# A change to a kernel

A Trainium2 kernel in Tile for eight cores. Each change is traced through the code before it is run; then its result is given, and at the end why.

## The inputs

From the reference program:

~~~python
D_MODEL = 1024
BATCH = 1
SEQ = 2048
DEPTH = 1
MIX_WIDTH = D_MODEL
SB_WIDTH = D_MODEL // 2
SB_HEADS = 8
SB_HEAD_DIM = SB_WIDTH // SB_HEADS
POOL_WIDTH = MIX_WIDTH - SB_WIDTH
POOL_WINDOWS = (2, 4, 8, 16)
POOL_GROUPS = len(POOL_WINDOWS)
POOL_GROUP_DIM = POOL_WIDTH // POOL_GROUPS
IN_WIDTH = 3 * SB_WIDTH + POOL_WIDTH
D_FF = -(-8 * D_MODEL // (3 * 256)) * 256
Q_BLOCK = 128
N_MOD = 6
EPS = 1e-6
kernel_name = "hybrid_stickbreak_pool_block"
_drawn_inputs = setup_float32
def setup_float32(seed: int = 0) -> dict:
    key = jax.random.key(0)
    ks = jax.random.split(key, 16)
    f32 = jnp.float32
    def nrm(k, shape, fan_in):
        return jax.random.normal(k, shape, f32) * fan_in ** -0.5
    def gain(k):
        return 1.0 + 0.05 * jax.random.normal(k, (DEPTH, D_MODEL), f32)
    return {
        "x": jax.random.normal(ks[0], (BATCH, SEQ, D_MODEL), f32),
        "c": jax.random.normal(ks[1], (BATCH, D_MODEL), f32),
        "w_cond": nrm(ks[2], (DEPTH, D_MODEL, N_MOD * D_MODEL), D_MODEL),
        "b_cond": 0.01 * jax.random.normal(ks[3], (DEPTH, N_MOD * D_MODEL), f32),
        "g_mix_pre": gain(ks[4]),
        "g_mix_post": gain(ks[5]),
        "w_in": nrm(ks[6], (DEPTH, D_MODEL, IN_WIDTH), D_MODEL),
        "w_pool": nrm(ks[7], (DEPTH, POOL_GROUPS, POOL_GROUP_DIM, POOL_GROUP_DIM), POOL_GROUP_DIM),
        "pool_scale": 1.0 + 0.1 * jax.random.normal(ks[8], (DEPTH, POOL_WIDTH), f32),
        "w_out": nrm(ks[9], (DEPTH, MIX_WIDTH, D_MODEL), MIX_WIDTH),
        "g_ffn_pre": gain(ks[10]),
        "g_ffn_post": gain(ks[11]),
        "w_gate": nrm(ks[12], (DEPTH, D_MODEL, D_FF), D_MODEL),
        "w_up": nrm(ks[13], (DEPTH, D_MODEL, D_FF), D_MODEL),
        "w_down": nrm(ks[14], (DEPTH, D_FF, D_MODEL), D_FF),
    }
def setup_float32(seed=0):
    import zlib
    import numpy as np
    out = dict(_drawn_inputs(seed))
    spreads = {}
    factors = {'b_cond': 3.724}
    for name, (base, spread) in spreads.items():
        noise = np.random.default_rng([zlib.crc32(name.encode()), seed]).standard_normal(out[name].shape)
        drawn = base * np.exp(spread * noise) if base else spread * noise
        out[name] = __import__('jax').numpy.asarray(drawn.astype(out[name].dtype))
    for name, factor in factors.items():
        out[name] = (out[name] * factor).astype(out[name].dtype)
    return out
def setup_inputs():
    return {k: jnp.asarray(v).astype(jnp.bfloat16) for k, v in setup_float32(0).items()}
~~~

## The kernel

This version passes the check below.

~~~python
import numpy as np
import ml_dtypes
from concourse import mybir
import concourse.bass as bass
from concourse.masks import make_identity
from concourse.libnrt import PhysicalAddress, get_dma_mask_from_physical, logical_to_physical_core_id
A = mybir.AluOpType
F = mybir.ActivationFunctionType
AX = mybir.AxisListType
BF = mybir.dt.bfloat16
F32 = mybir.dt.float32
EPS = 1e-6
WINS = (2, 4, 8, 16)
NFF = 22
NKT = 8
def input_shard_spec():
    eight = ("core_a", "core_b", "hbm")
    return {"w_cond": (None, eight, None), "c": (None, eight)}
def _bands():
    main = np.zeros((8, 2, 128, 4, 128), np.float32)
    halo = np.zeros((8, 3, 128, 4, 128), np.float32)
    j = np.arange(128)
    for r in range(8):
        for c in range(2):
            t = c * 1024 + r * 128 + j
            for g, win in enumerate(WINS):
                cnt = np.minimum(t + 1, win).astype(np.float32)
                for i in range(128):
                    main[r, c, i, g] = np.where((i <= j) & (i > j - win), 1.0 / cnt, 0.0) - (i == j)
                for p in range(16):
                    row = np.where(p - 16 > j - win, 1.0 / cnt, 0.0)
                    if r > 0:
                        halo[r, c, (r - 1) * 16 + p, g] = row
                    elif c == 1:
                        halo[r, 2, 7 * 16 + p, g] = row
    t = np.concatenate([main, halo], axis=1).transpose(0, 2, 1, 3, 4).reshape(1024, 5 * 512)
    return np.ascontiguousarray(t.astype(ml_dtypes.bfloat16))
def kernel(tc, ins, outs):
    with tc.manual_schedule(engines={mybir.EngineType.PE, mybir.EngineType.Activation, mybir.EngineType.DVE, mybir.EngineType.Pool, mybir.EngineType.SP}):
        _body(tc, ins, outs)
def _body(tc, ins, outs):
    nc = tc.nc
    G = [list(range(8))]
    out = outs[0]
    x = ins["x"]
    w_in = ins["w_in"]
    bands_d = nc.inline_tensor(_bands(), name="bands")
    A2A = dict(rearrange="R p S f -> S p R f")
    AG = dict(repeat="R p f -> S p R f")
    HAL = dict(repeat="R p f -> S (R p) f")
    def coll(dsts, srcs, pats):
        with tc.collective(replica_groups=G, shared_outs=dsts, sems=1) as cc:
            yield
            n = 0
            for d, src, pat in zip(dsts, srcs, pats):
                n += cc.remote_dma_broadcast_einops(d, src, remote_sem=cc.sems[0], **pat)
            cc.wait_inc(cc.sems[0], n, acquire=dsts)
        yield
    with tc.sbuf_pool(name="sb", bufs=1) as sb, tc.psum_pool(name="ps", bufs=1) as ps:
        def pd():
            return ps.tile([128, 512], F32, name="d", bufs=2)
        def pg():
            return ps.tile([128, 512], F32, name="g", bufs=2)
        def pz():
            return ps.tile([128, 512], F32, name="z", bufs=2)
        def pt():
            return ps.tile([128, 512], BF, name="t", bufs=1)
        def pat():
            return ps.tile([128, 512], BF, name="avb", tag="av", bufs=1)
        def pa():
            return ps.tile([128, 512], F32, name="av", tag="av", bufs=1)
        regA = sb.tile([128, 22528], BF, name="regA")
        win_t = regA[:, 0:16384].rearrange("p (k f) -> p k f", k=8)
        wc_t = regA[:, 16384:22528]
        wup = regA[:].rearrange("p (k f) -> p k f", k=8)
        wgate_t = sb.tile([128, 22528], BF, name="wgate")
        wgate = wgate_t[:].rearrange("p (k f) -> p k f", k=8)
        wout = sb.tile([128, 8, 1024], BF, name="wout")
        wpool = sb.tile([128, 4, 128], BF, name="wpool")
        xs = sb.tile([128, 2, 1024], BF, name="xs")
        band = sb.tile([128, 5, 4, 128], BF, name="band", tag="bx", bufs=1)
        ident = sb.tile([128, 128], BF, name="ident")
        onesb = sb.tile([128, 128], BF, name="onesb")
        onesf = sb.tile([128, 1], F32, name="onesf")
        nhalf = sb.tile([128, 1], F32, name="nhalf")
        maskb = sb.tile([128, 128], BF, name="maskb")
        ccol = sb.tile([128, 1], BF, name="ccol")
        vrow = sb.tile([128, 128], BF, name="vrow")
        vcol = sb.tile([128, 128], F32, name="vcol")
        rcvs = sb.tile([128, 3072], BF, name="rcvs")
        rcv = [rcvs[:, c * 1536:(c + 1) * 1536].rearrange("p (r f) -> p r f", r=8) for c in range(2)]
        kk = sb.tile([128, 2048], BF, name="kk")
        us = [sb.tile([128, 512], BF, name=f"us{c}") for c in range(2)]
        hal = [sb.tile([128, 512], BF, name=f"hal{c}") for c in range(2)]
        jk = sb.tile([128, 512], BF, name="jk")
        mods = sb.tile([128, 48], F32, name="mods")
        acol = sb.tile([128, 2, 8], F32, name="acol")
        sc = sb.tile([128, 1], BF, name="sc")
        sg0 = sb.tile([128, 1], F32, name="sg0")
        nc.vector.memset(nhalf[:], -0.5)
        nc.scalar.activation(sg0[:], nhalf[:], F.Sigmoid)
        nc.vector.memset(onesb[:], 1.0)
        nc.vector.memset(onesf[:], 1.0)
        nc.vector.memset(vrow[:], 0.0)
        nc.vector.memset(us[0][:], 0.0)
        make_identity(nc, ident[:])
        wrm = pd()
        def warm(n):
            for _ in range(n):
                nc.tensor.matmul(wrm[:], lhsT=onesb[:], rhs=us[0][:], start=True, stop=True)
        warm(10)
        nc.sync.dma_start(out=ccol[:], in_=ins["c"][0, :].rearrange("(p o) -> p o", o=1))
        nc.sync.dma_start(out=wc_t[:, 0:1024], in_=ins["w_cond"][0, :, 0:1024])
        nc.sync.dma_start(out=wc_t[:, 1024:2048], in_=ins["w_cond"][0, :, 1024:2048])
        pid = nc.sync.partition_id()
        nc.sync.dma_start(out=xs[:, 0], in_=x[0, bass.ds(pid * 128, 128), :])
        nc.scalar.dma_start(out=vrow[0:48, :], in_=ins["b_cond"][0, :].rearrange("(r f) -> r f", f=128))
        for i, n in enumerate(("g_mix_pre", "g_mix_post", "g_ffn_pre", "g_ffn_post")):
            nc.scalar.dma_start(out=vrow[48 + 8 * i:56 + 8 * i, :], in_=ins[n][0, :].rearrange("(r f) -> r f", f=128))
        nc.scalar.dma_start(out=vrow[80:84, :], in_=ins["pool_scale"][0, :].rearrange("(r f) -> r f", f=128))
        def load_win(k):
            nc.sync.dma_start(out=win_t[:, k, 0:1536], in_=w_in[0, k * 128:(k + 1) * 128, 0:1536])
        load_win(0)
        def ms_tile():
            return sb.tile([128, 1], F32, name="ms", bufs=4)
        def rstd_a(ms):
            t = sb.tile([128, 1], F32, name="rt", bufs=2)
            if len(ms) == 1:
                nc.vector.tensor_scalar(t[:], ms[0], EPS, None, A.add)
            else:
                nc.vector.tensor_scalar(t[:], ms[0], ms[1], EPS, A.add, A.add)
            return t
        def rstd_b(t):
            r = sb.tile([128, 1], F32, name="rr", bufs=2)
            nc.gpsimd.tensor_tensor(r[:], t[:], nhalf[:], A.pow)
            return r
        def transp8(src_bf, alt=False):
            tps = [ps.tile([128, 512], BF, name="db", tag="d", bufs=2) for _ in range(2)] if alt else [pt(), pat()]
            for k in range(8):
                nc.tensor.transpose(tps[k // 4][:, (k % 4) * 128:(k % 4 + 1) * 128], src_bf[:, k * 128:(k + 1) * 128], ident[:])
            return tps
        def evac_mod(tps, a, sh):
            hT = sb.tile([128, 8, 128], BF, name="hT", bufs=2)
            for k in range(4):
                nc.scalar.activation(hT[:, k], tps[0][:, k * 128:(k + 1) * 128], F.Identity, bias=sh[:, k:k + 1], scale=a[:, k:k + 1])
                j = k + 4
                nc.vector.tensor_scalar(hT[:, j], tps[1][:, k * 128:(k + 1) * 128], a[:, j:j + 1], sh[:, j:j + 1], A.mult, A.add)
            return hT
        nc.scalar.activation(sg0[:], ccol[:], F.Sigmoid)
        nc.vector.tensor_tensor(sc[:], ccol[:], sg0[:], A.mult)
        def mod_mm(lo, hi, tile):
            for j in range(lo, hi):
                nc.tensor.matmul(tile[:, j - lo:j - lo + 1], lhsT=wc_t[:, j * 128:(j + 1) * 128], rhs=sc[:], start=True, stop=True)
        def mod_fin(lo, hi, mg):
            nc.vector.tensor_reduce(mods[:, lo:hi], mg[:].rearrange("p r f -> p f r"), AX.X, A.add)
            nc.vector.tensor_tensor(mods[:, lo:hi], mods[:, lo:hi], vcol[:, lo:hi], A.add)
        pm = pa()
        mod_mm(0, 16, pm)
        warm(4)
        msa = sb.tile([128, 16], F32, name="msa")
        mga = sb.tile([128, 8, 16], F32, name="mga")
        nc.vector.tensor_copy(msa[:], pm[:, 0:16])
        nc.vector.tensor_copy(win_t[:, 1, 0:1], msa[:, 0:1])
        load_win(1)
        nc.sync.dma_start(out=xs[:, 1], in_=x[0, bass.ds(pid * 128 + 1024, 128), :])
        for k in range(2, 8):
            load_win(k)
        def load_u(k):
            nc.sync.dma_start(out=win_t[:, k, 1536:2048], in_=w_in[0, k * 128:(k + 1) * 128, 1536:2048])
        for k in range(8):
            load_u(k)
        xns = []
        def x_chain(c):
            ms = [ms_tile(), ms_tile()]
            for h in range(2):
                nc.scalar.activation(jk[:], xs[:, c, h * 512:(h + 1) * 512], F.Square, scale=1.0 / 32, accum_out=ms[h][:])
            r = rstd_b(rstd_a([ms[0][:], ms[1][:]]))
            xn = sb.tile([128, 1024], BF, name="xn", bufs=1)
            nc.vector.tensor_scalar(xn[:], xs[:, c], r[:], None, A.mult)
            xns.append(xn)
        g0 = coll([mga[:]], [msa[:]], [AG])
        next(g0)
        next(g0)
        x_chain(0)
        for _ in g0:
            pass
        e1src = [[None], [None]]
        e1 = [coll([rcv[c][:]], e1src[c], [A2A]) for c in range(2)]
        next(e1[0])
        vtb = ps.tile([128, 512], BF, name="vtb", tag="g", bufs=2)
        nc.tensor.transpose(vtb[:, 0:128], vrow[:], ident[:])
        nc.vector.tensor_copy(vcol[:], vtb[:, 0:128])
        tp0 = transp8(xns[0])
        warm(3)
        mod_fin(0, 16, mga)
        nc.vector.scalar_tensor_tensor(acol[:, 0], mods[:, 8:16], 1.0, vcol[:, 48:56], A.add, A.mult)
        hT0 = evac_mod(tp0, acol[:, 0], mods[:, 0:8])
        x_chain(1)
        nc.gpsimd.memset(maskb[:], 0.0)
        nc.gpsimd.affine_select(maskb[:], maskb[:], [[-1, 128]], A.is_gt, -1e30, base=0, channel_multiplier=1)
        nc.gpsimd.memset(kk[64:128, :], 0.0)
        NM = 3
        mbuf = [sb.tile([128, 513], F32, name=f"m{i}") for i in range(NM)]
        pbuf = [sb.tile([128, 513], F32, name=f"P{i}") for i in range(4)]
        for i in range(NM):
            nc.vector.memset(mbuf[i][:, 512:513], 1.0)
        def proj_units(c, hT, mk):
            qp, kp = mk(), mk()
            vp = pg()
            for k in range(8):
                for h in range(8):
                    t = (qp, kp)[h // 4]
                    nc.tensor.matmul(t[:, (h % 4) * 128:(h % 4 + 1) * 128], lhsT=win_t[:, k, h * 128:(h + 1) * 128],
                                     rhs=hT[:, k], start=(k == 0 and h % 4 == 0), stop=(k == 7), skip_group_check=True)
                nc.tensor.matmul(vp[:], lhsT=hT[:, k], rhs=win_t[:, k, 1024:1536], start=(k == 0), stop=(k == 7))
                yield
            snd = sb.tile([128, 2048], BF, name="snd", tag="scr", bufs=1)[:, 0:1536].rearrange("p (h f) -> p h f", h=8)
            sv = snd.rearrange("p (a b) f -> p b a f", b=2)
            for b in range(2):
                nc.scalar.copy(sv[0:64, b, :, 0:128], qp[64 * b:64 * b + 64, :].rearrange("p (a t) -> p a t", a=4))
                nc.vector.tensor_copy(sv[64:128, b, :, 0:128], kp[64 * b:64 * b + 64, :].rearrange("p (a t) -> p a t", a=4))
            nc.scalar.copy(snd[:, :, 128:192], vp[:].rearrange("p (h f) -> p h f", h=8))
            if c == 0:
                nc.vector.memset(wc_t[:, 2048:2049], 0.0)
            e1src[c][0] = snd
            if c == 1:
                yield
            for _ in e1[c]:
                pass
            yield
        def copy_k(c):
            nc.vector.tensor_copy(kk[0:64, c * 1024:(c + 1) * 1024].rearrange("p (r t) -> p r t", r=8), rcv[c][64:128, :, 0:128])
        def u_units(c, hT):
            up = pg()
            for k in range(8):
                nc.tensor.matmul(up[:], lhsT=hT[:, k], rhs=win_t[:, k, 1536:2048], start=(k == 0), stop=(k == 7))
                if k % 2 == 1:
                    yield
            nc.scalar.copy(us[c][:], up[:])
            yield
        gg = []
        msb = sb.tile([128, 32], F32, name="msb")
        mgb = sb.tile([128, 8, 32], F32, name="mgb")
        xb = coll([mgb[:], hal[0][:]], [msb[:], us[0][112:128, :]], [AG, HAL])
        yb = coll([hal[1][:]], [us[1][112:128, :]], [HAL])
        def mods_b1():
            pm = pg()
            mod_mm(16, 48, pm)
            yield
            nc.scalar.copy(msb[:], pm[:, 0:32])
            yield
        def mods_b2():
            mod_fin(16, 48, mgb)
            nc.vector.scalar_tensor_tensor(acol[:, 1], mods[:, 32:40], 1.0, vcol[:, 64:72], A.add, A.mult)
            gcs = []
            for i, (mo, go) in enumerate(((16, 56), (40, 72))):
                gc = sb.tile([128, 8], BF, name=f"gc{i}")
                nc.vector.tensor_tensor(gc[:], mods[:, mo:mo + 8], vcol[:, go:go + 8], A.mult)
                gcs.append(gc)
            yield
            for i in range(2):
                g = sb.tile([128, 1024], BF, name=f"gg{i}")
                for h in range(2):
                    gp = pg()
                    for j in range(4):
                        k = h * 4 + j
                        nc.tensor.matmul(gp[:, j * 128:(j + 1) * 128], lhsT=gcs[i][:, k:k + 1].to_broadcast([128, 128]), rhs=ident[:], start=True, stop=True, skip_group_check=True)
                    nc.scalar.copy(g[:, h * 512:(h + 1) * 512], gp[:])
                    if h == 0:
                        yield
                gg.append(g)
                yield
        pieces = []
        for tb in range(16):
            L = (tb + 1) * 128
            top = (L - 1) // 512
            for j in range(top, -1, -1):
                lo, hi = j * 512, min(j * 512 + 512, L)
                pieces.append(dict(tb=tb, lo=lo, n=hi - lo, diag=hi == L, first=j == top, last=j == 0))
        NC0 = sum(p["tb"] < 8 for p in pieces)
        NP = len(pieces)
        avt = {}
        def att_z(q):
            p = pieces[q]
            tb, lo, n = p["tb"], p["lo"], p["n"]
            z = pd() if q < 4 else pz()
            nc.tensor.matmul(z[:, 0:n], lhsT=rcv[tb // 8][:, tb % 8, 0:128], rhs=kk[:, lo:lo + n], start=True, stop=not p["diag"], skip_group_check=True)
            if p["diag"]:
                nc.tensor.matmul(z[:, n - 128:n], lhsT=ident[:], rhs=maskb[:], start=False, stop=True, skip_group_check=True)
            nc.scalar.activation(mbuf[q % NM][:, 512 - n:512], z[:, 0:n], F.Sigmoid, scale=-0.125)
        def att_scan(q):
            p = pieces[q]
            n = p["n"]
            m = mbuf[q % NM]
            P = pbuf[q % 4]
            o = 512 - n
            nc.vector.tensor_tensor_scan(P[:, o:513][:, ::-1], m[:, o:513][:, ::-1], onesf[:].to_broadcast([128, n + 1]),
                                         1.0 if p["first"] else pieces[q - 1]["carry"], A.mult, A.mult)
            p["carry"] = P[:, o:o + 1]
        def att_sub(q):
            p = pieces[q]
            n = p["n"]
            P = pbuf[q % 4]
            o = 512 - n
            p["w"] = w = sb.tile([128, 512], BF, name="w", bufs=5)
            eng = nc.gpsimd
            eng.tensor_tensor(w[:, 0:n], P[:, o + 1:513], P[:, o:512], A.subtract)
        def att_T(q):
            p = pieces[q]
            n = p["n"]
            if q % 2 == 0:
                tp = pt()
            else:
                tag = "g" if q < 20 else "d"
                tp = ps.tile([128, 512], BF, name="tq", tag=tag, bufs=2)
            for b in range(n // 128):
                nc.tensor.transpose(tp[:, b * 128:(b + 1) * 128], p["w"][:, b * 128:(b + 1) * 128], ident[:])
            p["wT"] = wT = sb.tile([128, 512], BF, name="wT", bufs=3)
            nc.scalar.copy(wT[:, 0:n], tp[:, 0:n])
        def att_av(q):
            p = pieces[q]
            tb, lo, n = p["tb"], p["lo"], p["n"]
            c, i = tb // 8, tb % 8
            if c not in avt:
                avt[c] = pa()
            for b in range(n // 128):
                sblk = lo // 128 + b
                nc.tensor.matmul(avt[c][:, i * 64:(i + 1) * 64], lhsT=p["wT"][:, b * 128:(b + 1) * 128],
                                 rhs=rcv[sblk // 8][:, sblk % 8, 128:192],
                                 start=(p["first"] and b == 0), stop=(p["last"] and b == n // 128 - 1), skip_group_check=True)
        LT, LA = 5, 6
        snd2s = {}
        rcv2s = [sb.tile([128, 8, 64], BF, name=f"rcv2{c}") for c in range(2)]
        e2src = [[None], [None]]
        e2 = [coll([rcv2s[c][:]], e2src[c], [A2A]) for c in range(2)]
        def att_done(c):
            snd2s[c] = sb.tile([128, 8, 64], BF, name="snd2", bufs=1)
            nc.scalar.copy(snd2s[c][:].rearrange("p i f -> p (i f)"), avt[c][:])
            e2src[c][0] = snd2s[c][:]
            for _ in e2[c]:
                pass
        def att_steps():
            fast = (NC0 - 1, NP - 1)
            Ts, avs = {}, {}
            for q in range(NP):
                e = 1 if q in fast else 0
                Ts.setdefault(q + LT - e, []).append(q)
                avs.setdefault(q + LA - e, []).append(q)
            for s in range(NP + LA - 1):
                if s < NP:
                    att_z(s)
                if 0 <= s - 2 < NP:
                    att_scan(s - 2)
                if 0 <= s - 3 < NP:
                    att_sub(s - 3)
                yield s, 0
                for q in avs.get(s, ()):
                    att_av(q)
                    if q in fast:
                        att_done(fast.index(q))
                for q in Ts.get(s, ()):
                    att_T(q)
                yield s, 1
        def pool_units(c, mixT):
            pp = pg()
            for g in range(4):
                gs = slice(g * 128, (g + 1) * 128)
                nc.tensor.matmul(pp[:, gs], lhsT=us[c][:, gs], rhs=band[:, c, g], start=True, stop=False, skip_group_check=True)
                if c == 0:
                    nc.tensor.matmul(pp[:, gs], lhsT=hal[0][:, gs], rhs=band[:, 2, g], start=False, stop=True, skip_group_check=True)
                else:
                    nc.tensor.matmul(pp[:, gs], lhsT=hal[1][:, gs], rhs=band[:, 3, g], start=False, stop=False, skip_group_check=True)
                    nc.tensor.matmul(pp[:, gs], lhsT=hal[0][:, gs], rhs=band[:, 4, g], start=False, stop=True, skip_group_check=True)
            pl = sb.tile([128, 512], BF, name="pl", bufs=1)
            nc.scalar.copy(pl[:], pp[:])
            yield
            py = pg()
            for g in range(4):
                gs = slice(g * 128, (g + 1) * 128)
                nc.tensor.matmul(py[:, gs], lhsT=wpool[:, g], rhs=pl[:, gs], start=True, stop=True, skip_group_check=True)
            for g in range(4):
                gs = slice(g * 128, (g + 1) * 128)
                nc.scalar.activation(mixT[:, 4 + g], py[:, gs], F.Copy, scale=vcol[:, 80 + g:81 + g])
            yield
        res = {}
        mixTs = [sb.tile([128, 8, 128], BF, name=f"mixT{c}") for c in range(2)]
        def mixer_units(c):
            mixT = mixTs[c]
            mx = [pd(), pd()] if c == 0 else [pz(), pz()]
            def mm(ks):
                for k in ks:
                    for h in range(2):
                        nc.tensor.matmul(mx[h][:], lhsT=mixT[:, k], rhs=wout[:, k, h * 512:(h + 1) * 512],
                                         start=(k == 4), stop=(k == 3))
            for k in (4, 5, 6, 7):
                mm((k,))
                yield
            rcv2 = rcv2s[c]
            tp = pt()
            for k in range(4):
                nc.tensor.transpose(tp[:, k * 128:(k + 1) * 128], rcv2[:, 2 * k:2 * k + 2, :].rearrange("p a f -> p (a f)"), ident[:])
            nc.scalar.copy(mixT[:, 0:4].rearrange("p k t -> p (k t)"), tp[:, 0:512])
            yield
            mm((0, 1))
            yield
            mm((2, 3))
            x1 = sb.tile([128, 1024], F32, name="x10") if c == 0 else sb.tile([128, 1280], F32, name="x11", tag="bx", bufs=1)[:, 0:1024]
            ms = [ms_tile(), ms_tile()]
            for h in range(2):
                hs = slice(h * 512, (h + 1) * 512)
                g = 1 - h
                nc.scalar.activation(jk[:], mx[g][:], F.Square, scale=1.0 / 32, accum_out=ms[g][:])
                nc.vector.tensor_tensor(x1[:, hs], mx[h][:], gg[0][:, hs], A.mult)
            r = rstd_b(rstd_a([ms[0][:], ms[1][:]]))
            yield
            ms2 = [ms_tile(), ms_tile()]
            for h in range(2):
                hs = slice(h * 512, (h + 1) * 512)
                nc.vector.scalar_tensor_tensor(x1[:, hs], x1[:, hs], r[:], xs[:, c, hs], A.mult, A.add)
                nc.scalar.activation(jk[:], x1[:, hs], F.Square, scale=1.0 / 32, accum_out=ms2[h][:])
            r2 = rstd_b(rstd_a([ms2[0][:], ms2[1][:]]))
            yield
            xn = sb.tile([128, 1024], BF, name="xn", bufs=1)
            for h in range(2):
                hs = slice(h * 512, (h + 1) * 512)
                nc.scalar.activation(xn[:, hs], x1[:, hs], F.Copy, scale=r2[:])
            yield
            res[c] = (x1, xn)
            yield
        def ffn_units(c):
            x1, xn = res[c]
            h2T = evac_mod(transp8(xn, alt=(c == 0)), acol[:, 1], mods[:, 24:32])
            if c == 1:
                nc.scalar.activation(sg0[:], nhalf[:], F.Silu)
            yield
            if c == 0:
                hff = sb.tile([128, NFF, 128], BF, name="hff")
            else:
                hff = rcvs[:, 0:NFF * 128].rearrange("p (f t) -> p f t", f=NFF)
            for j in range(NFF // 2):
                gu = pg()
                for k in range(8):
                    for q in range(4):
                        W = wgate if q < 2 else wup
                        f = (2 * j + q % 2) * 128
                        nc.tensor.matmul(gu[:, q * 128:(q + 1) * 128], lhsT=W[:, k, f:f + 128], rhs=h2T[:, k],
                                         start=(k == 0 and q == 0), stop=(k == 7), skip_group_check=True)
                    if k % 2 == 1 and k < 7:
                        yield
                sg = sb.tile([128, 256], F32, name="sg", bufs=2)
                if c == 0:
                    nc.scalar.activation(sg[:], gu[:, 0:256], F.Sigmoid)
                    nc.vector.tensor_tensor(sg[:], sg[:], gu[:, 0:256], A.mult)
                else:
                    nc.scalar.activation(sg[:], gu[:, 0:256], F.Silu)
                nc.vector.tensor_tensor(hff[:, 2 * j:2 * j + 2].rearrange("p a t -> p (a t)"), sg[:], gu[:, 256:512], A.mult)
                yield
            gu_done[0] = 1
            dn = [pd(), pd()]
            for f in range(NFF):
                wd = wd_tiles.pop(0)
                for h in range(2):
                    nc.tensor.matmul(dn[h][:], lhsT=hff[:, f], rhs=wd[:, h * 512:(h + 1) * 512],
                                     start=(f == 0), stop=(f == NFF - 1))
                yield
            scr = sb.tile([128, 1024], F32, name="scr", tag="scr", bufs=1)
            ms = [ms_tile(), ms_tile()]
            for h in range(2):
                g = 1 - h
                nc.scalar.activation(jk[:], dn[g][:], F.Square, scale=1.0 / 32, accum_out=ms[g][:])
                nc.vector.tensor_tensor(scr[:, h * 512:(h + 1) * 512], dn[h][:], gg[1][:, h * 512:(h + 1) * 512], A.mult)
            r = rstd_b(rstd_a([ms[0][:], ms[1][:]]))
            yield
            for q in range(4):
                qs = slice(q * 256, (q + 1) * 256)
                nc.vector.scalar_tensor_tensor(xs[:, c, qs], scr[:, qs], r[:], x1[:, qs], A.mult, A.add)
            yield
        gat0 = tc.dram_tile([1024, 1024], BF, name="gat0")
        def gather(c):
            np_ = 1 if c == 0 else 4
            if c == 0:
                dsts = [gat0[:]]
                dst = lambda i, r: gat0[r * 128:(r + 1) * 128, :]
            else:
                ga = wgate_t[:, 0:8192].rearrange("p (i r f) -> p i r f", i=4, r=8)
                dsts = [ga[:, i] for i in range(4)]
                dst = lambda i, r: ga[:, i, r]
            w = 1024 // np_
            with tc.collective(replica_groups=G, shared_outs=dsts, sems=np_ + 1) as cc:
                yield
                if c == 0:
                    passed = cc.remote_sem_update_broadcast(cc.sems[1]).ins
                for arm in tc.SwitchCoreId([mybir.EngineType.Pool], n=128):
                    rank = arm.logical % 8
                    base = arm.logical - rank
                    phys = [logical_to_physical_core_id(base + r, arm.node_id_4, trn_type="TRN2") for r in range(8)]
                    masks = [get_dma_mask_from_physical(p, phys[0]) for p in phys]
                    to = PhysicalAddress.from_phys(phys[0], node_id=arm.node_id_4)
                    for i in range(np_):
                        cc.remote_dma(dst(i, rank), xs[:, c, i * w:(i + 1) * w], remote_sem=cc.sems[i], pid=to.pnc, routing_id=to.rid, dma_engine_mask=masks[rank])
                    if rank == 0:
                        for i in range(np_):
                            cc.wait_inc(cc.sems[i], sum(m.bit_count() for m in masks), acquire=[dsts[i]])
                if c == 0:
                    cc.wait_inc(cc.sems[1], passed.remote_sem_inc(), acquire=dsts)
            if c == 0:
                with tc.If(pid == 0):
                    for h in range(4):
                        nc.sync.dma_start(out=out[0, h * 256:(h + 1) * 256, :], in_=gat0[h * 256:(h + 1) * 256, :])
            else:
                for i in range(4):
                    eng = nc.scalar if i % 2 else nc.sync
                    eng.dma_start(out=out[0, 1024:2048, i * w:(i + 1) * w].rearrange("(r p) f -> p r f", p=128), in_=ga[:, i])
            yield
        def take(g, n=1):
            v = None
            for _ in range(n):
                try:
                    v = next(g)
                except StopIteration:
                    return "end"
            return v
        def drain(g):
            while take(g) != "end":
                pass
        p0 = proj_units(0, hT0, pd)
        take(p0, 2)
        hT1 = evac_mod(transp8(xns[1]), acol[:, 0], mods[:, 0:8])
        p1 = proj_units(1, hT1, pz)
        take(p0, 3)
        take(p1)
        take(p0, 2)
        take(p1)
        take(p0)
        take(p0)
        next(e1[1])
        take(p1, 4)
        for lo in range(2048, 6144, 352):
            hi = min(lo + 352, 6144)
            nc.sync.dma_start(out=wc_t[:, lo:hi], in_=ins["w_cond"][0, :, lo:hi])
        for q in range(5):
            nc.sync.dma_start(out=band[:, q].rearrange("p g f -> p (g f)"), in_=bands_d[bass.ds(pid * 128, 128), q * 512:(q + 1) * 512])
        nc.sync.dma_start(out=wpool[:], in_=ins["w_pool"][0].rearrange("g k d -> k g d"))
        for k in range(8):
            for lo, hi in ((0, 352), (352, 704), (704, 1024)):
                nc.sync.dma_start(out=wout[:, k, lo:hi], in_=ins["w_out"][0, k * 128:(k + 1) * 128, lo:hi])
        drain(p0)
        copy_k(0)
        wd_tiles = []
        gu_done = [0]
        def ffn_loads(W, nm):
            for lo in range(0, 2816, 352):
                    kn = 1 if nm == "w_gate" and lo < 2112 else 2
                    for k in range(0, 8, kn):
                        nc.sync.dma_start(out=W[:, k:k + kn, lo:lo + 352],
                                          in_=ins[nm][0, k * 128:(k + kn) * 128, lo:lo + 352].rearrange("(k p) f -> p k f", p=128))
        def down_loads(c, fs=range(NFF)):
            for f in fs:
                if c == 1 and f < 8:
                    wd = wout[:, f]
                else:
                    wdt = sb.tile([128, 1024], BF, name="wd", bufs=9)
                    wd = wdt[:]
                nc.sync.dma_start(out=wd, in_=ins["w_down"][0, f * 128:(f + 1) * 128, :])
                wd_tiles.append(wd)
        u0, u1 = u_units(0, hT0), u_units(1, hT1)
        b1 = mods_b1()
        m0 = mixer_units(0)
        mb = mods_b2()
        m1 = mixer_units(1)
        pu0, pu1 = pool_units(0, mixTs[0]), pool_units(1, mixTs[1])
        f0 = ffn_units(0)
        ev = {
            (0, 1): lambda: take(p1),
            (1, 1): lambda: take(p1),
            (2, 1): lambda: (take(p1), take(u0, 2)),
            (3, 1): lambda: take(u0, 2),
            (4, 1): lambda: (drain(p1), take(b1)),
            (5, 1): lambda: (drain(u0), take(b1)),
            (7, 1): lambda: next(xb),
            (9, 1): lambda: (drain(xb), ffn_loads(wgate, "w_gate")),
            (10, 1): lambda: copy_k(1),
            (14, 1): lambda: next(e2[0]),
            (16, 1): lambda: (take(pu0), take(mb)),
            (17, 0): lambda: drain(pu0),
            (18, 0): lambda: take(m0),
            (18, 1): lambda: (take(m0), take(mb)),
            (19, 0): lambda: (take(m0), take(mb)),
            (19, 1): lambda: take(m0),
            (20, 0): lambda: take(m0),
            (20, 1): lambda: take(m0),
            (21, 0): lambda: take(m0),
            (21, 1): lambda: take(u1, 2),
            (22, 0): lambda: take(m0),
            (22, 1): lambda: take(u1, 2),
            (23, 0): lambda: drain(m0),
            (23, 1): lambda: (drain(u1), ffn_loads(wup, "w_up"), down_loads(0)),
            (24, 0): lambda: take(f0),
            (26, 1): lambda: next(yb),
            (27, 1): lambda: drain(yb),
            (34, 1): lambda: take(mb),
            (35, 1): lambda: drain(mb),
            (36, 0): lambda: take(pu1),
            (37, 0): lambda: drain(pu1),
            (NP - 1, 1): lambda: next(e2[1]),
            (NP + 2, 0): lambda: take(m1),
            (NP + 2, 1): lambda: take(m1),
            (NP + 3, 0): lambda: take(m1),
            (NP + 3, 1): lambda: take(m1),
        }
        for key in att_steps():
            if key in ev:
                ev[key]()
            if key > (24, 0):
                take(f0)
        take(f0, 5)
        for n in (2, 2, 2, 2, 2):
            take(m1)
            take(f0, n)
        while take(m1) != "end":
            take(f0, 1)
        down_loads(1, range(17))
        while gu_done[0] == 0:
            take(f0)
        f1 = ffn_units(1)
        while True:
            take(f1)
            if take(f0) == "end":
                break
        g0 = gather(0)
        take(g0)
        take(f1, 3)
        drain(g0)
        down_loads(1, range(17, NFF))
        gu_done[0] = 0
        take(f1, 2)
        g1 = gather(1)
        while gu_done[0] == 0:
            take(f1)
        take(f1, 3)
        take(g1)
        drain(f1)
        drain(g1)
~~~

## The check

Each version is built for the chip and then run in the instruction-level simulator with its race detector on. The run must end, and the outputs must be finite and agree with the reference within bounds. A version can fail by a data race, a semaphore race, a deadlock, NaN or inf, wrong values, a read of memory that it has not written, or a refusal by the build. The simulator fills memory that was never written with NaN and refuses most reads of bytes that still belong to an earlier tile. Tile gives a tile its slot at its first write; tiles of one tag take their slots in the order in which the code first writes them, while other ready work may be reordered; a deadlock over slots is found when the kernel is built.

## Change 1, to the kernel above

~~~diff
--- before.py
+++ after.py
@@ -230,6 +230,10 @@
             yield
         def copy_k(c):
             nc.vector.tensor_copy(kk[0:64, c * 1024:(c + 1) * 1024].rearrange("p (r t) -> p r t", r=8), rcv[c][64:128, :, 0:128])
+        def fill(n):
+            for _ in range(n):
+                wt = pg()
+                nc.tensor.matmul(wt[:], lhsT=onesb[:], rhs=wout[:, 0, 0:512], start=True, stop=True)
         def u_units(c, hT):
             up = pg()
             for k in range(8):
@@ -328,7 +332,7 @@
                 nc.tensor.matmul(avt[c][:, i * 64:(i + 1) * 64], lhsT=p["wT"][:, b * 128:(b + 1) * 128],
                                  rhs=rcv[sblk // 8][:, sblk % 8, 128:192],
                                  start=(p["first"] and b == 0), stop=(p["last"] and b == n // 128 - 1), skip_group_check=True)
-        LT, LA = 5, 6
+        LT, LA = 4, 5
         snd2s = {}
         rcv2s = [sb.tile([128, 8, 64], BF, name=f"rcv2{c}") for c in range(2)]
         e2src = [[None], [None]]
@@ -396,14 +400,12 @@
                 mm((k,))
                 yield
             rcv2 = rcv2s[c]
-            tp = pt()
+            tp = ps.tile([128, 512], BF, name="tr", tag="g", bufs=2) if c == 0 else pt()
             for k in range(4):
                 nc.tensor.transpose(tp[:, k * 128:(k + 1) * 128], rcv2[:, 2 * k:2 * k + 2, :].rearrange("p a f -> p (a f)"), ident[:])
             nc.scalar.copy(mixT[:, 0:4].rearrange("p k t -> p (k t)"), tp[:, 0:512])
             yield
-            mm((0, 1))
-            yield
-            mm((2, 3))
+            mm((0, 1, 2, 3))
             x1 = sb.tile([128, 1024], F32, name="x10") if c == 0 else sb.tile([128, 1280], F32, name="x11", tag="bx", bufs=1)[:, 0:1024]
             ms = [ms_tile(), ms_tile()]
             for h in range(2):
@@ -423,7 +425,10 @@
             xn = sb.tile([128, 1024], BF, name="xn", bufs=1)
             for h in range(2):
                 hs = slice(h * 512, (h + 1) * 512)
-                nc.scalar.activation(xn[:, hs], x1[:, hs], F.Copy, scale=r2[:])
+                if h == 0:
+                    nc.scalar.activation(xn[:, hs], x1[:, hs], F.Copy, scale=r2[:])
+                else:
+                    nc.vector.tensor_scalar(xn[:, hs], x1[:, hs], r2[:], None, A.mult)
             yield
             res[c] = (x1, xn)
             yield
@@ -580,22 +585,21 @@
             (7, 1): lambda: next(xb),
             (9, 1): lambda: (drain(xb), ffn_loads(wgate, "w_gate")),
             (10, 1): lambda: copy_k(1),
-            (14, 1): lambda: next(e2[0]),
-            (16, 1): lambda: (take(pu0), take(mb)),
-            (17, 0): lambda: drain(pu0),
-            (18, 0): lambda: take(m0),
-            (18, 1): lambda: (take(m0), take(mb)),
-            (19, 0): lambda: (take(m0), take(mb)),
+            (13, 1): lambda: next(e2[0]),
+            (15, 1): lambda: (take(pu0), take(mb)),
+            (16, 0): lambda: drain(pu0),
+            (17, 0): lambda: take(m0),
+            (17, 1): lambda: (take(m0), take(mb)),
+            (18, 0): lambda: (take(m0), take(mb)),
+            (18, 1): lambda: take(m0),
+            (19, 0): lambda: take(m0),
             (19, 1): lambda: take(m0),
-            (20, 0): lambda: take(m0),
-            (20, 1): lambda: take(m0),
-            (21, 0): lambda: take(m0),
-            (21, 1): lambda: take(u1, 2),
-            (22, 0): lambda: take(m0),
-            (22, 1): lambda: take(u1, 2),
-            (23, 0): lambda: drain(m0),
-            (23, 1): lambda: (drain(u1), ffn_loads(wup, "w_up"), down_loads(0)),
-            (24, 0): lambda: take(f0),
+            (20, 0): lambda: (take(m0), take(u1)),
+            (21, 0): lambda: (take(m0), take(u1, 2)),
+            (21, 1): lambda: fill(1),
+            (22, 0): lambda: (drain(m0), take(u1), fill(1)),
+            (22, 1): lambda: (drain(u1), ffn_loads(wup, "w_up"), down_loads(0)),
+            (23, 0): lambda: take(f0),
             (26, 1): lambda: next(yb),
             (27, 1): lambda: drain(yb),
             (34, 1): lambda: take(mb),
@@ -611,7 +615,7 @@
         for key in att_steps():
             if key in ev:
                 ev[key]()
-            if key > (24, 0):
+            if key > (23, 0):
                 take(f0)
         take(f0, 5)
         for n in (2, 2, 2, 2, 2):
~~~

### Trace

1. The hunks, in order.
   - `fill(n)`: new helper. It takes a `pg()` tile (PSUM tag "g", bufs=2) and does one matmul from `onesb` and `wout[:, 0, 0:512]`.
   - `LT, LA = 4, 5`: moves every `att_T` and `att_av` one step earlier. Touches tags "t", "g", "d", "av", `w`, `wT`, and the step of `att_done`.
   - `mixer_units`: for c == 0 the transpose tile goes from tag "t" to tag "g". `mm((0, 1, 2, 3))` merges two units, so there is one yield fewer.
   - `xn`: its second half moves to VectorE.
   - `ev`: e2[0], pu0, m0, mb, u1, the loads and the f0 start move one step or so earlier, with two `fill` calls.
   - The loop's threshold becomes `key > (23, 0)`.

2. `fill`. `onesb` is set by memset at the start. `wout[:, 0]` is loaded by the three `nc.sync.dma_start` pieces before `att_steps`, and `down_loads(1, ...)` overwrites `wout` only much later. The operands are bf16 from SBUF into one 512-column fp32 bank. Nothing reads the tile, so its slot frees when its own matmul ends. The operands close; the slots are taken up in step 8.

3. Piece counts. tb 0..3 give one piece each, 4..7 two, 8..11 three, 12..15 four. So NC0 = 12, NP = 40 and `fast = (11, 39)`. T(q) is at q+4 and av(q) at q+5, one less for 11 and 39. The loop is `range(44)`, s = 0..43.
   - First: sub(0) at 3, T(0) at 4, av(0) at 5.
   - Middle: sub(11) runs at s = 14 before T(10) and T(11) of the same step; av(10), av(11) and `att_done(0)` are at 15.
   - Last: sub(39) at 42, T(38) and T(39) at 42, av and `att_done(1)` at 43.
   
   Is any `p["w"]` or `p["wT"]` used before it is made? No: sub precedes T and T precedes av in each case. At most about three `w` tiles of five are live, and two `wT` of three.

4. Collectives. `next(e2[0])` at (13, 1) comes before `att_done(0)` at s = 15, and `next(e2[1])` at (39, 1) before s = 43. xb drains at (9, 1), before e2[0] opens. yb opens at (26, 1), after `us[1]` is copied by `drain(u1)` at (22, 1). No two of these overlap, and no new increment can meet another's wait.

5. The m0 chain. `take(m0)` 1 to 4 are at (17, 0)..(18, 1); the transposes are at (19, 0), after `rcv2s[0]` has arrived at s = 15. The merged `mm` is at (19, 1) and needs `gg[0]`. mb takes are at (15, 1), (17, 1) and (18, 0); the third appends `gg[0]`. The remaining units are at (20, 0) and (21, 0), with the drain at (22, 0), so `res[0]` exists before f0 starts at (23, 0). Since k=3 is still the last matmul, `stop=(k == 3)` still ends the group. m1 is drained to "end", so its missing yield is harmless.

6. `xn` on VectorE: `xn[:, hs]`, `x1[:, hs]` and the `[128, 1]` scalar `r2` are in SBUF from partition 0. `tensor_scalar` takes an fp32 per-partition scalar, which the Trainium skill allows. Legal.

7. Tag "d" later on: m0's `mx` tiles end at (19, 1), the alt transposes of f0 come at (23, 0), and T(21) is the first odd piece with tag "d", at s = 25. f0's `dn` pair comes at its 46th take, after 42 takes in the loop, when T(39) is over. This closes.

8. Tag "g" with two slots is the remaining question, since odd pieces with `q < 20` take it and now arrive one step earlier. Are there ever three live tiles? Late window first: u1's `up` lives from (20, 0) to (22, 1), while T(17) at 21, T(19) at 23 and the fills each finish within their step. That is two at most. "tr" at (19, 0) is copied in its own unit. T(11) at 14 is over before `pp` at (15, 1). These close.

9. Early window, which the diff leaves in place: `(2, 1): (take(p1), take(u0, 2))`, `(3, 1): take(u0, 2)`, `(4, 1): (drain(p1), take(b1))`, `(5, 1): (drain(u0), take(b1))`.
   - p1 has taken six units before the loop; units 7, 8 and 9 come at (0, 1), (1, 1) and (2, 1). Unit 9 holds `nc.scalar.copy(snd[:, :, 128:192], vp[:]...)`, which ends `vp`.
   - At (2, 1) `up = pg()` is first written. Four takes bring it through k=7 at (3, 1). Its reader `nc.scalar.copy(us[c][:], up[:])` is in the fifth take, which is at (5, 1).
   - At (4, 1) `pm = pg()` is written by `mod_mm(16, 48, pm)`. Its reader `nc.scalar.copy(msb[:], pm[:, 0:32])` is in the second take, also at (5, 1).
   
   So from (4, 1) to (5, 1) both "g" slots are held, by `up` and `pm`.

10. Where does T(1) fall? `Ts.setdefault(q + LT - e, [])` puts q = 1 at s = 5. `att_steps` issues `att_T(q)` between `yield s, 0` and `yield s, 1`, so T(1) is written before the event (5, 1) runs. q = 1 is odd and below 20, so `tag = "g"`, bufs=2: a third "g" tile. With LT = 5 it fell at s = 6, after both copies, when the two slots were free.

11. Can the third tile get a slot? Its two transposes (n = 256) need `up`'s slot, which frees only after the ScalarE copy into `us[0]`. ScalarE's list has `nc.scalar.copy(wT[:, 0:n], tp[:, 0:n])` for q = 1 ahead of that copy, and it needs the transposes. The cycle is: transposes, slot of `up`, copy to `us[0]`, ScalarE order, copy to `wT`, transposes. The other slot gives no way out, since the `msb` copy is also behind.

12. Could the `us[0]` copy be moved ahead? It is ready once `up` is complete, and a free scheduler could pick it. But `tc.manual_schedule(engines={...})` names all five engines, Activation and PE among them, which reads as keeping each engine in written order. The Trainium skill calls ScalarE's queue strict FIFO, so nothing on the chip lifts the later copy past the waiting one. How the builder treats the named engines is not printed; this is the remaining doubt.

13. Weighing: data order, values, operands and collectives close in steps 2 to 7. The one fault met is the third "g" tile at s = 5, early in the attention loop and independent of timing if the written order holds. The forecast is a deadlock over PSUM slots, found when the kernel is built: T(1) waits for `up`'s bank while the copy that frees it stands behind T(1)'s own evacuation.

Verdict before the run: it deadlocks (chance of passing: 10 in 100).

### Result

The version deadlocked.

~~~text
concourse.bass_interp.DeadlockException: Deadlock detected!
Tile tq_595 (needed by I-596, InstMatmult from kernel.py::321) is waiting for a slot of tag 'g' of pool 'ps' (bufs=2); all of that tag's slots are held by g_525, g_554.
If the tiles on a line above must be live at the same time, raise bufs= for their tag or give some of them another tag.
Core 0, ins I-597, InstMatmult from kernel.py::321 deadlocked waiting for instruction I-596, InstMatmult from kernel.py::321 to start in instruction I-597
Core 0, ins I-599, InstTensorCopy from kernel.py::323 deadlocked waiting for instruction I-597, InstMatmult from kernel.py::321 to complete in instruction I-599
Core 0, ins I-599, InstTensorCopy from kernel.py::323 deadlocked waiting for instruction I-596, InstMatmult from kernel.py::321 to complete in instruction I-599
Core 0, ins I-600, InstTensorCopy from kernel.py::243 deadlocked waiting for instruction I-599, InstTensorCopy from kernel.py::323 to start in instruction I-600
Core 0, ins I-601, InstTensorCopy from kernel.py::254 deadlocked waiting for instruction I-600, InstTensorCopy from kernel.py::243 to start in instruction I-601
Core 0, ins I-603, InstMatmult from kernel.py::291 deadlocked waiting for instruction I-597, InstMatmult from kernel.py::321 to start in instruction I-603
Core 0, ins I-604, InstMatmult from kernel.py::293 deadlocked waiting for instruction I-603, InstMatmult from kernel.py::291 to start in instruction I-604
Core 0, ins I-605, InstActivation from kernel.py::294 deadlocked waiting for instruction I-603, InstMatmult from kernel.py::291 to complete in instruction I-605
Core 0, ins I-605, InstActivation from kernel.py::294 deadlocked waiting for instruction I-604, InstMatmult from kernel.py::293 to complete in instruction I-605
Core 0, ins I-605, InstActivation from kernel.py::294 deadlocked waiting for instruction I-601, InstTensorCopy from /op
~~~

## Trying a fix

Steps 9 to 11 found this fault. `tq_595` is the tile of T(1), first written by I-596 (line 321); `g_525` and `g_554` are `up` and `pm`. I-599 is T(1)'s ScalarE copy, with I-600 (line 243, the `us` copy) and I-601 (line 254, the `msb` copy) queued behind it.

~~~diff
--- before.py
+++ after.py
@@ -316,5 +316,5 @@
                 tp = pt()
             else:
-                tag = "g" if q < 20 else "d"
+                tag = "g" if 1 < q < 20 else "d"
                 tp = ps.tile([128, 512], BF, name="tq", tag=tag, bufs=2)
             for b in range(n // 128):
~~~

T(1) at s = 5 takes a "d" bank: the last earlier users, z(2) and z(3), are read by their Sigmoid at s = 2 and 3, and the next are `mx` at (17, 0). T(3) at s = 7 finds `up` and `pm` already copied at (5, 1). Later "g" windows hold at most two tiles. The remaining risk is an order or race fault elsewhere that the deadlock hid; none shows in the recount. Chance of passing: 88 in 100.

The patched version passed the check.

The run confirms that T(1) in a "d" bank breaks the ring and that no second fault was hidden; the patched version was not run on a chip. The patch cures the fault. It keeps `LT, LA = 4, 5` and the rest of the change, and gives up nothing but T(1)'s choice of tag. Moving the `us` copy to (4, 1), ahead of `pm`, would be another place to mend, though it was not tried.

## Why change 1 failed

The rule that decides the case comes from the message: with all of a tag's slots held, a new tile waits, and the ScalarE copies are kept in written order, so a copy that would free a slot cannot pass the new tile's own evacuation. In the first kernel LT = 5 put T(1) at s = 6, after both copies in event (5, 1), so the two "g" slots were free when it came.

On a chip. The build stops while the instructions are being ordered, so no program exists and nothing reaches a chip.

The trace in hindsight. The forecast was right. Steps 9 to 11 decided it, and they hold against the code. Recounted, p1's ninth unit at (2, 1), u0's fifth take at (5, 1), NP = 40 and f0's 42 loop takes hold too. Step 12 rested on builder behaviour that is not printed, and left open whether the `us` copy could be lifted ahead. The message settles that: the copy is waiting for T(1)'s own evacuation to start. The trace named no second fault, and the patched version, which moves only T(1) to another tag, passed.

To carry over. When a change moves a pipeline stage, recount per tag which tiles are live at each step. Check whether the copy that frees a slot is written after the new tile's own evacuation on the same in-order engine.
